# A change to a kernel

A Trainium2 kernel in raw Bass. Each change is traced through the code before it is run; then its result is given, and at the end why.

## The inputs

From the reference program:

~~~python
D_MODEL = 1024
BATCH = 1
SEQ = 512
DEPTH = 2
CHUNK = 64
D_FF = 2816
SSD_WIDTH = D_MODEL // 2
SSD_HEAD_DIM = 64
SSD_HEADS = SSD_WIDTH // SSD_HEAD_DIM
SSD_GROUPS = 2
SSD_STATE = 64
SSD_CONV = 4
SSD_CONV_DIM = SSD_WIDTH + 2 * SSD_GROUPS * SSD_STATE
HG_WIDTH = D_MODEL - SSD_WIDTH
HG_HEADS = 8
HG_VAL_HEAD = HG_WIDTH // HG_HEADS
HG_KEY_HEAD = 64
HG_KEY_DIM = HG_HEADS * HG_KEY_HEAD
HG_CHUNK = 16
D_MIX = SSD_WIDTH + HG_WIDTH
D_PROJ = SSD_WIDTH + SSD_CONV_DIM + SSD_HEADS + 2 * HG_KEY_DIM + 2 * HG_WIDTH
NORM_EPS = 1e-6
kernel_name = "hymba_ssd_hgrn2_macaron_trunk"
_drawn_inputs = setup_inputs
def setup_inputs(seed: int = 0) -> dict:
    key = jax.random.key(seed)
    ks = jax.random.split(key, 24)
    f32 = jnp.float32
    def nrm(k, shape, fan_in):
        return jax.random.normal(k, shape, f32) * (fan_in ** -0.5)
    def gain(k, shape):
        return 1.0 + 0.05 * jax.random.normal(k, shape, f32)
    u = jax.random.uniform(ks[11], (DEPTH, SSD_HEADS), f32)
    dt0 = jnp.exp(u * (jnp.log(0.1) - jnp.log(0.001)) + jnp.log(0.001))
    dt_bias = dt0 + jnp.log(-jnp.expm1(-dt0))
    return {
        "x": jax.random.normal(ks[0], (BATCH, SEQ, D_MODEL), f32),
        "ffn1_norm": gain(ks[1], (DEPTH, D_MODEL)),
        "ffn1_w_gate": nrm(ks[2], (DEPTH, D_MODEL, D_FF), D_MODEL),
        "ffn1_w_up": nrm(ks[3], (DEPTH, D_MODEL, D_FF), D_MODEL),
        "ffn1_w_down": nrm(ks[4], (DEPTH, D_FF, D_MODEL), D_FF),
        "mix_norm": gain(ks[5], (DEPTH, D_MODEL)),
        "w_in": nrm(ks[6], (DEPTH, D_MODEL, D_PROJ), D_MODEL),
        "ssd_conv_w": nrm(ks[7], (DEPTH, SSD_CONV, SSD_CONV_DIM), SSD_CONV),
        "ssd_conv_b": 0.02 * jax.random.normal(ks[8], (DEPTH, SSD_CONV_DIM), f32),
        "ssd_dt_bias": dt_bias,
        "ssd_a_log": jnp.log(jax.random.uniform(ks[9], (DEPTH, SSD_HEADS), f32, 1.0, 16.0)),
        "ssd_d": gain(ks[10], (DEPTH, SSD_HEADS)),
        "ssd_norm_w": gain(ks[12], (DEPTH, SSD_WIDTH)),
        "hg_lb_logits": 0.5 * jax.random.normal(ks[13], (DEPTH, HG_KEY_DIM), f32),
        "hg_norm_w": gain(ks[14], (DEPTH, HG_VAL_HEAD)),
        "w_out": nrm(ks[15], (DEPTH, D_MIX, D_MODEL), D_MIX),
        "ffn2_norm": gain(ks[16], (DEPTH, D_MODEL)),
        "ffn2_w_gate": nrm(ks[17], (DEPTH, D_MODEL, D_FF), D_MODEL),
        "ffn2_w_up": nrm(ks[18], (DEPTH, D_MODEL, D_FF), D_MODEL),
        "ffn2_w_down": nrm(ks[19], (DEPTH, D_FF, D_MODEL), D_FF),
        "final_norm": gain(ks[20], (D_MODEL,)),
    }
def setup_inputs(seed=0):
    import zlib
    import numpy as np
    out = dict(_drawn_inputs(seed))
    spreads = {}
    factors = {'ssd_conv_b': 2.851}
    for name, (base, spread) in spreads.items():
        noise = np.random.default_rng([zlib.crc32(name.encode()), seed]).standard_normal(out[name].shape)
        drawn = base * np.exp(spread * noise) if base else spread * noise
        out[name] = __import__('jax').numpy.asarray(drawn.astype(out[name].dtype))
    for name, factor in factors.items():
        out[name] = (out[name] * factor).astype(out[name].dtype)
    return out
~~~

## The kernel

This version passes the check below. Parts that the changes do not touch are left out, as marked.

~~~python
import numpy as np
import concourse.bass as bass
from concourse import mybir
from concourse.alu_op_type import AluOpType as ALU
from contextlib import ExitStack
F32 = mybir.dt.float32
F32R = mybir.dt.float32r
I32 = mybir.dt.int32
ACT = mybir.ActivationFunctionType
AX = mybir.AxisListType
P = 128
DEPTH = 2
T = 512
TC = T // P
D = 1024
KD = D // P
FF = 2816
NJ = FF // P
SSD_W = 512
GN = 128
NP = 4
HALF = 64
# ... lines 23 to 25 left out
EPS = 1e-6
BIG = 1e38
MAGIC = float(0x5F3759DF)
NS = 4
BW = KD * P
# ... lines 31 to 41 stand in the diff
for _n, (_kind, _) in enumerate(PROJ):
    PBLOCKS += [(_n, 0, 4), (_n, 4, 8)] if _kind == "B" else [(_n, 0, 8)]
# ... lines 44 to 50 left out
CW = WN + 3 * KD
CB = CW + 6 * 4
SN = CB + 6
# ... lines 54 to 59 left out
OLB = LB + NP
# ... lines 61 to 69 stand in the diff
        self.sem, self.per, self.first = sem, per, before + credit + 1
    def upto(self, l, k):
        return l * self.per + (k + self.first)
class Steps:
    def __init__(self, eng, sem):
        self.eng, self.sem, self.base, self.n = eng, sem, 0, 0
    def did(self, ins):
        ins.then_inc(self.sem, 1)
        self.n += 1
    def settle(self):
        self.eng.wait_ge(self.sem, self.base + self.n)
def trunk_kernel(nc, x_in, cols, first_norm, logits, up1, dn1, mix, dtw, up2, dn2, out):
    ctx = ExitStack()
    with ctx:
        def sb(name, shape, dt=F32, at=ctx):
            return at.enter_context(nc.sbuf_tensor(name, shape, dt))
        def ev(name, per=0, before=0, credit=0):
            return Event(ctx.enter_context(nc.semaphore(name)), per, before, credit)
# ... lines 88 to 94 left out
        t1 = sb("t1", [P, T])
        acc = sb("acc", [P, T])
        sq = sb("sq", [P, T])
        g2 = sb("g2", [P, 2, T])
# ... lines 99 to 105 left out
        ident = sb("ident", [P, P])
        ones = sb("ones", [P, P])
# ... lines 108 to 113 stand in the diff
        REGION = 27 * 1024 + 256 + 62 * 1024
        arena = sb("arena", [P, REGION // 4])
        base = nc.sbuf_base - REGION
        def place(name, shape, kib, dt=F32, start=0):
# ... lines 118 to 124 left out
        cf = place("cf", [P, T], 8)
# ... lines 126 to 128 left out
        dts = place("dts", [P, 2, TC, 8], 18)
        wend = place("wend", [P, TC, 8], 18.5)
# ... lines 131 to 133 left out
        def put(name, shape, kib, dt=F32):
            return place(name, shape, kib, dt, S0)
        bf = put("bf", [P, T], 0)
        dtb = put("dtb", [8, T], 2)
        km = put("km", [P, NP, T], 4)
# ... lines 139 to 146 left out
        sm = put("sm", [P, 2, 2, T], 34)
# ... lines 148 to 150 left out
        xde = put("xde", [P, TC, P], 2)
        gs = put("gs", [P, 2, T], 12)
        xs = put("xs", [P, 2, T], 16)
        zs = put("zs", [P, 2, T], 20)
        lm = put("lm", [P, 2, T], 24)
        cx = put("cx", [P, 2, T], 28)
# ... lines 157 to 175 stand in the diff
        full = [ev(f"raw_full{s}") for s in range(NS)]
# ... lines 177 to 186 left out
        x_low = ev("x_low", 3 * KD, KD)
# ... lines 188 to 193 stand in the diff
        hid = ev("hid", 2 * NJ)
# ... lines 195 to 198 left out
        tanh = ev("tanh", len(TANHS))
        tanh_used = ev("tanh_used", len(TANHS), credit=2)
# ... lines 201 to 215 left out
        dt_tok = ev("dt_tok", 1)
# ... lines 217 to 228 left out
        o_done = ev("o_done", NP)
# ... lines 230 to 236 stand in the diff
        hg_low = ev("hg_low", NP)
# ... lines 238 to 245 stand in the diff
        xde_made = ev("xde_made", NP)
        lm_made = ev("lm_made", 2 * NP)
        cx_made = ev("cx_made", 2 * NP)
        s_contrib = ev("s_contrib", NP)
        s_state = ev("s_state", NP)
        y_done = ev("y_done", NP)
# ... lines 252 to 258 stand in the diff
        out_made = ev("out_made")
# ... lines 260 to 298 left out
            def made(ins, n):
                ins.then_inc(consts.sem, 1)
                pool.wait_ge(consts.sem, n)
# ... lines 302 to 330 left out
        def _(act):
# ... lines 332 to 344 left out
            with act.Fori(0, DEPTH) as l:
# ... lines 346 to 374 left out
                def ready(e, k=0):
                    act.wait_ge(e.sem, e.upto(l, k))
                def do(e, out, in_, f, **kw):
                    act.activation(out, in_, f, **kw).then_inc(e.sem, 1)
# ... lines 379 to 384 left out
                def conv_tanh(t):
                    ready(conv, CONVS.index(t))
                    do_tanh(("cv", t), conv_src(t))
                def plain_tanh(kind, p):
                    ready(proj_out, AT[kind, p])
                    do_tanh((kind, p), g2[:, 0, :])
# ... lines 391 to 420 left out
                def hg_out(p):
                    ready(o_done, p)
                    do(o_out, km[:, p, :], bank(7), ACT.Square)
                    do(o_out, b[:, p, :], bank(7), ACT.Copy)
                def ssd_exps(p):
                    for h in range(2):
                        k = 2 * p + h
                        ready(sums, k)
                        if p >= 1:
                            ready(s_state, p - 1)
# ... lines 431 to 438 stand in the diff
                    ready(y_gated, p)
                    if p == 2:
                        ready(group_sum, 0)
                    do(y_sq, sqb[:] if p % 2 else sq[:], y2[:, p % 3, :], ACT.Square)
                def ssd_hi(p):
                    ready(ssd_y, p)
                    do(ssd_high, shi[:, p, :], y2[:, p % 3, :], ACT.Copy)
                def hg_hi(p):
                    ready(hg_y, p)
                    do(hg_high, ohi[:, p, :], b[:, p, :], ACT.Copy)
                for n, (kind, pr) in enumerate(PROJ):
# ... lines 450 to 452 left out
                    if kind == "f":
                        ready(proj_out, n)
                        do(f_exp, km[:, pr, :], g2[:, pr % 2, :], ACT.Exp, scale=-1.0)
# ... lines 456 to 473 stand in the diff
                        p = (n - 9) // 2
# ... lines 475 to 507 stand in the diff
                ffn(1, FFN2, 2 * KD, WN + 2 * KD)
        @block.vector
        def _(dve):
# ... lines 511 to 531 stand in the diff
                dve.wait_ge(x_high.sem, x_high.upto(l, k))
                stt(hlo[:, m, :], x[:, m, :], gain, hhi[:, m, :].bitcast(F32), ALU.mult, ALU.subtract)\
                    .then_inc(x_low.sem, 1)
                dve.wait_ge(x_sq.sem, x_sq.upto(l, k))
                if m == 0:
                    dve.tensor_copy(acc[:], sq[:]).then_inc(x_sum.sem, 1)
                else:
                    dve.wait_ge(x_sum.sem, x_sum.upto(l, k - 1))
# ... lines 540 to 546 stand in the diff
            dve.wait_ge(loaded.sem, 64)
            did(dve.tensor_copy(lt[:, 0, :], lg[:, 0, :]))
# ... lines 549 to 552 left out
            tt(lg[:], lg[:], lt[:, 0:1, :].to_broadcast([P, DEPTH, NP]), ALU.subtract).then_inc(lg_max.sem, 1)
# ... lines 554 to 582 left out
            with dve.Fori(0, DEPTH) as l:
                own.base, own.n = l * DVE_STEPS + ahead, 0
                dve.wait_ge(dve_step, own.base)
                dve.wait_ge(x_low.sem, x_low.upto(l, -1))
                dve.tensor_copy(par[:], par_all[:, l, :]).then_inc(par_set.sem, 1)
                dve.wait_ge(par_set.sem, par_set.upto(l, 0))
                def ready(e, k=0):
                    dve.wait_ge(e.sem, e.upto(l, k))
                def made(e, ins):
                    ins.then_inc(e.sem, 1)
                def alone():
                    settle()
                    did(dve.memset(spare[:], 0.0))
                def col(c):
# ... lines 597 to 602 stand in the diff
                            k = NJ * c + jj
                            dve.wait_ge(blk.sem, blk.upto(l, wb + 2 * jj) + NS * i)
                            made(g_out, tt(g2[:, jj, :], bank(jj), r[:], ALU.mult))
                            dve.wait_ge(blk.sem, blk.upto(l, wb + 2 * jj + 1) + NS * i)
                            made(u_out, tt(u2[:, jj, :], bank(2 + jj), r[:], ALU.mult))
                            dve.wait_ge(u_out.sem, u_out.upto(l, k) + 2 * i)
                            dve.wait_ge(silu_g.sem, silu_g.upto(l, k) + 2 * i)
                            made(hid, tt(u2[:, jj, :], g2[:, jj, :], u2[:, jj, :], ALU.mult))
                            dve.wait_ge(hid_high.sem, hid_high.upto(l, k) + 2 * i)
                            made(hid_low, tt(alo[:, 2 * i + jj, :], u2[:, jj, :],
                                             ahi[:, 2 * i + jj, :].bitcast(F32), ALU.subtract))
                    for m in range(KD):
                        def down(m):
                            ready(blk, wb + UP_BLOCKS + 3 * m + 2)
                            return stt(x[:, m, :], bank(DOWN + m % 2), 0.5, x[:, m, :], ALU.mult, ALU.add)
# ... lines 618 to 624 stand in the diff
                    src = bank(n % 3)
                    if kind == "f":
# ... lines 627 to 638 left out
                def silu(kind, half, dst, e=None):
                    i = TANHS.index(kind)
                    ready(tanh, i)
                    made(tanh_used, stt(dst, th[:, i % 2, :], 1.0, half, ALU.add, ALU.mult))
# ... lines 643 to 650 left out
                def scan_f(p):
                    ready(f_log, p)
                    made(f_sum, dve.tensor_tensor_scan(b[:, p, :], keep16[:], b[:, p, :], 0.0,
                                                       ALU.mult, ALU.add))
# ... lines 655 to 672 left out
                def convolve(t, n):
                    dst = {"B": bf[:], "C": cf[:]}[t] if isinstance(t, str) else xs[:, t % 2, :]
                    i = {"B": CONV_B, "C": CONV_C}.get(t, t)
                    ready(proj_out, n)
                    did(ts(dst, xr[:, n % 2, 0:T], col(CW + 4 * i), col(CB + i), ALU.mult, ALU.add))
                    for k in range(1, 4):
                        settle()
                        ins = stt(dst, xr[:, n % 2, k:T + k], col(CW + 4 * i + k), dst, ALU.mult, ALU.add)
                        if k < 3:
                            did(ins)
                        else:
                            made(conv, ins)
                    ready(conv, CONVS.index(t))
                def conv_out(t):
                    dst = {"B": bf[:], "C": cf[:]}[t] if isinstance(t, str) else xs[:, t % 2, :]
                    silu(("cv", t), dst, dst)
# ... lines 689 to 719 left out
                def hg_scan(p):
                    ready(decay, p)
                    ready(contrib_out, 4 * p + 3)
                    made(state, dve.tensor_tensor_scan(
                        ctr[:].rearrange("p v c -> p (v c)"), dec[:].rearrange("p v c -> p (v c)"),
                        ctr[:].rearrange("p v c -> p (v c)"), 0.0, ALU.mult, ALU.add))
                def ssd_common():
# ... lines 727 to 731 left out
                    made(dt_tok, dve.tensor_copy(dts[:].rearrange("p a c h -> p (a c h)"),
# ... lines 733 to 744 stand in the diff
                                      by_head(dts[:, 0], p), ALU.mult))
# ... lines 746 to 769 stand in the diff
                    gg = slice(HALF * g, HALF * g + HALF)
# ... lines 771 to 784 left out
                def ssd_gate(p):
                    ready(y_done, p)
                    if p == 3:
                        ready(ssd_low, 0)
# ... lines 789 to 808 stand in the diff
                    if p == 3:
                        ready(group_sum, 1)
                    made(hg_low, tt(olo[p][:], b[:, p, :], ohi[:, p, :].bitcast(F32), ALU.subtract))
# ... lines 812 to 818 stand in the diff
                    if kind == "f":
# ... lines 820 to 899 stand in the diff
                ssd_lo(2)
# ... lines 901 to 907 left out
# ... lines 908 to 913 stand in the diff
            for m in range(KD):
                dve.wait_ge(out_turned.sem, m + 1)
                dve.tensor_copy(stage[:, :, m * P:(m + 1) * P], in_tiles(bank(m))).then_inc(out_tok.sem, 1)
        @block.tensor
        def _(pe):
# ... lines 919 to 923 left out
            for m in range(KD):
                pe.wait_ge(x_tile.sem, x_tile.upto(0, m - KD - 2))
# ... lines 926 to 928 left out
                last.then_inc(x_turned.sem, 1)
            def products(dst, q, piece, moving, start, stop):
# ... lines 931 to 933 left out
                mm(dst, whi[:, q, s], ml, start=False, stop=False)
# ... lines 935 to 941 stand in the diff
                def ready(e, k=0):
                    pe.wait_ge(e.sem, e.upto(l, k))
# ... lines 944 to 946 left out
                def ffn(c, wb):
                    ph = 2 * c
                    def up(i, peeled):
                        for jj in range(2):
                            for kind in range(2):
                                q = 2 * jj + kind
                                free = (g_out, u_out)[kind]
                                pe.wait_ge(free.sem, free.upto(l, NJ * c + jj - 2) + 2 * i)
                                pe.wait_ge(split.sem, split.upto(l, wb + q) + NS * i)
                                for k in range(KD):
                                    if peeled and q == 0:
                                        h_ready(ph, k)
                                    last = products(bank(2 * kind + jj), q, k, h_tile(k), k == 0, k == KD - 1)
# ... lines 960 to 965 stand in the diff
                    with pe.Fori(0, 2) as i:
                        for mm4 in range(4):
                            pe.wait_ge(x_tile.sem, x_tile.upto(l, KD * ph + mm4 - 2) + 4 * i)
                            for s, (j0, j1) in enumerate(DN_PIECES):
                                w = wb + UP_BLOCKS + 3 * mm4 + s
                                ready(hid_low, NJ * c + j1 - 1)
                                pe.wait_ge(split.sem, split.upto(l, w) + 12 * i)
# ... lines 973 to 977 left out
                def cols_of(c):
                    return slice(c * P, (c + 1) * P)
                def common():
# ... lines 981 to 989 left out
                    last.then_inc(dt_turned.sem, 1)
                    ready(conv_silu_b, TANHS.index(("cv", "C")))
                    for g in range(2):
                        gg = slice(HALF * g, HALF * g + HALF)
                        for c in range(TC):
                            last = mm(bank(4 + g)[:, cols_of(c)], bf[gg, cols_of(c)], cf[gg, cols_of(c)],
# ... lines 996 to 1001 stand in the diff
# ... lines 1002 to 1008 left out
                    last.then_inc(turned.sem, 1)
# ... lines 1010 to 1020 left out
                def hg_contribs(p):
# ... lines 1022 to 1024 left out
                    for rr in range(4):
                        rows = slice(32 * rr, 32 * rr + 32)
                        for c in range(TC):
                            for h in range(2):
                                hh = slice(HALF * h, HALF * h + HALF)
                                last = mm(bank(3 + rr)[hh, cols_of(c)], kdt[rows, c, hh], vm[rows, c, :, hh],
                                          start=True, stop=True)
                        last.then_inc(contrib.sem, 1)
                def hg_outs(p):
                    ready(state, p)
# ... lines 1035 to 1040 stand in the diff
                            mm(bank(7)[hh, cols_of(c)], vt[:, p % 2, c, hh], sm[:, p % 2, h, cols_of(c)],
# ... lines 1042 to 1046 left out
                    last.then_inc(o_done.sem, 1)
# ... lines 1048 to 1064 left out
                def ssd_contribs(p):
                    gg = slice(HALF * (p // 2), HALF * (p // 2) + HALF)
                    ready(xde_made, p)
                    if p:
                        ready(s_state, p - 1)
                    for c in range(TC - 1):
                        last = mm(bank(6)[gg, cols_of(c)], bt[:, c, gg], xde[:, c, :], start=True, stop=True)
                    last.then_inc(s_contrib.sem, 1)
                def ssd_outs(p):
                    gg = slice(HALF * (p // 2), HALF * (p // 2) + HALF)
                    ready(s_state, p)
# ... lines 1076 to 1085 stand in the diff
                            mm(bank(7)[hh, cols_of(c)], xdt[:, c, hh], lm[:, h, cols_of(c)],
                               start=c == 0, stop=False, skip_group_check=True)
                        for c in range(1, TC):
                            last = mm(bank(7)[hh, cols_of(c)], st[gg, c, hh], cx[gg, h, cols_of(c)],
                                      start=False, stop=c == TC - 1, skip_group_check=True)
# ... lines 1091 to 1114 stand in the diff
                    if k0 == 0:
                        ready(proj_out, n - 3)
                    for k in range(k0, k1):
                        if n == 0:
                            h_ready(1, k)
                        last = products(bank(n % 3), w % NS, k - k0, h_tile(k), k == 0, k == KD - 1)
                    last.then_inc(blk.sem, 1)
                    if k1 < KD:
# ... lines 1123 to 1152 stand in the diff
                        if m == 0:
                            if k < NP:
                                ready(ssd_low, k)
                            else:
                                ready(hg_low, k - NP)
                        moving = ((shi[:, k, :], slo[:, k, :]) if k < NP
# ... lines 1159 to 1172 stand in the diff
                    ready(x_tile, KD + m - 2)
                    out_products(m, SOON)
# ... lines 1175 to 1180 stand in the diff
                    last = pe.transpose(bank(m)[:, c * P:(c + 1) * P], ont[:, m, c * P:(c + 1) * P], ident[:])
                last.then_inc(out_turned.sem, 1)
# ... lines 1183 to 1232 left out
~~~

## The check

Each version is built for the chip and then run in the instruction-level simulator with its race detector on. The run must end, and the outputs must be finite and agree with the reference within bounds. A version can fail by a data race, a semaphore race, a deadlock, NaN or inf, wrong values, a read of memory that it has not written, or a refusal by the build. The simulator fills memory that was never written with NaN and refuses most reads of bytes that still belong to an earlier tile.

## Change 1, to the kernel above

~~~diff
--- before.py
+++ after.py
@@ -31,11 +31,12 @@
 UP_BLOCKS = 2 * NJ
 DN_PIECES = [(0, 8), (8, 15), (15, 22)]
 DN_BLOCKS = KD * len(DN_PIECES)
-PROJ = ([("f", p) for p in range(NP)] + [("dt", 0), ("B", 0), ("C", 0)]
+PROJ = ([("f", 0), ("f", 1), ("B", 0), ("f", 2), ("dt", 0), ("f", 3), ("C", 0)]
         + [(k, p) for p in range(NP) for k in ("q", "i")]
-        + [("g", 0), ("g", 1)]
+        + [("g", 0)]
         + [(k, p) for p in range(NP) for k in ("xs", "z")]
-        + [("g", 2), ("g", 3)])
+        + [("g", 1), ("g", 2), ("g", 3)])
+Q0, X0 = 7, 16
 NPROJ = len(PROJ)
 AT = {kp: n for n, kp in enumerate(PROJ)}
 PBLOCKS = []
@@ -61,9 +62,9 @@
 NEGA = OLB + NP
 NCOL = NEGA + 1
 CONV_B, CONV_C = 4, 5
-TANHS = ([("cv", "B"), ("cv", "C")] + [("q", p) for p in range(NP)] + [("g", 0), ("g", 1)]
-         + [x for p in range(NP) for x in (("cv", p), ("z", p))] + [("g", 2), ("g", 3)])
-DVE_STEPS = 150
+TANHS = ([("cv", "B"), ("cv", "C")] + [("q", p) for p in range(NP)] + [("g", 0)]
+         + [x for p in range(NP) for x in (("cv", p), ("z", p))] + [("g", 1), ("g", 2), ("g", 3)])
+DVE_STEPS = 158
 CONVS = ["B", "C", 0, 1, 2, 3]
 class Event:
     def __init__(self, sem, per=0, before=0, credit=0):
@@ -108,6 +109,10 @@
         causal = sb("causal", [P, P])
         block16 = sb("block16", [P, P])
         keep16 = sb("keep16", [P, T])
+        rt = sb("rt", [P, TC])
+        rht = sb("rht", [P, TC, 8])
+        rgt = sb("rgt", [P, TC])
+        ntn = sb("ntn", [P, 2, TC * 8])
         parity = sb("parity", [P, 2])
         par8 = sb("par8", [P, 2, 4])
         headsum = sb("headsum", [P, NP * 8])
@@ -157,19 +162,17 @@
         st = put("st", [P, TC, P], 32)
         y2 = put("y2", [P, 3, T], 34)
         sqb = put("sqb", [P, T], 58)
-        rh = put("rh", [8, T], 60)
         shi = put("shi", [P, NP, T], 42, F32R)
         slo = put("slo", [P, NP, T], 50, F32R)
         ohi = put("ohi", [P, NP, T], 4, F32R)
         olo = [put(f"olo{p}", [P, T], kib, F32R) for p, kib in enumerate((40, 2, 60, 58))]
         eh = u2
-        rg = g2[:, 1, :]
         ps = ctx.enter_context(nc.psum_tensor("ps", [P, 8, T], F32))
         def bank(i):
             return ps[:, i, :]
         def in_tiles(ap):
             return ap.rearrange("p (c t) -> p c t", c=TC)
-        DOWN, NORM = 4, 6
+        DOWN, NORM, GROUP = 4, 6, (7, 6)
         loaded = ev("loaded")
         stored = ev("stored")
         consts = ev("consts")
@@ -188,6 +191,8 @@
         x_sq = ev("x_sq", 3 * KD, KD)
         x_sum = ev("x_sum", 3 * KD, KD)
         norm_sum = ev("norm_sum", 3)
+        norm_rms = ev("norm_rms", 3)
+        norm_spread = ev("norm_spread", 3)
         g_out = ev("g_out", 2 * NJ, credit=2)
         u_out = ev("u_out", 2 * NJ, credit=2)
         silu_g = ev("silu_g", 2 * NJ)
@@ -230,7 +235,7 @@
         o_out = ev("o_out", 2 * NP)
         head_sum = ev("head_sum", 1)
         head_norm = ev("head_norm", 1)
-        head_rms = ev("head_rms", NP)
+        head_spread = ev("head_spread", 2 * NP)
         head_used = ev("head_used", NP)
         hg_y = ev("hg_y", NP)
         hg_high = ev("hg_high", NP)
@@ -238,8 +243,9 @@
         x_tok = ev("x_tok", NP)
         sums = ev("sums", 2 * NP)
         sums_exp = ev("sums_exp", 2 * NP)
-        to_end = ev("to_end", 2 * NP)
-        to_end_exp = ev("to_end_exp", 2 * NP)
+        last_sums = ev("last_sums", 1)
+        to_end = ev("to_end", 1)
+        to_end_exp = ev("to_end_exp", 1)
         seg = ev("seg", 2 * NP)
         seg_exp = ev("seg_exp", 2 * NP)
         xdt_made = ev("xdt_made", NP)
@@ -252,7 +258,8 @@
         y_gated = ev("y_gated", NP)
         y_sq = ev("y_sq", NP)
         group_sum = ev("group_sum", 2)
-        group_read = ev("group_read", 2)
+        group_norm = ev("group_norm", 2)
+        group_spread = ev("group_spread", 2)
         ssd_y = ev("ssd_y", NP)
         ssd_high = ev("ssd_high", NP)
         ssd_low = ev("ssd_low", NP)
@@ -431,8 +438,6 @@
                         do(sums_exp, eh[:, h, :], bank(4 + h), ACT.Exp)
                     for h in range(2):
                         k = 2 * p + h
-                        ready(to_end, k)
-                        do(to_end_exp, wend[:, :, k], wend[:, :, k], ACT.Exp)
                         ready(seg, k)
                         do(seg_exp, lm[:, h, :], lm[:, h, :], ACT.Exp)
                 def ssd_sq(p):
@@ -456,18 +461,19 @@
                     if kind == "dt":
                         ready(dt_abs)
                         do(dt_exp, acb[:], acb[:], ACT.Exp)
+                    if kind == "B":
+                        conv_tanh("B")
+                    if kind == "C":
                         for p in range(NP):
                             ready(f_gate, p)
                             do(f_log, b[:, p, :], b[:, p, :], ACT.Ln)
                         ready(dt_exp)
                         do(dt_log, acb[:], acb[:], ACT.Ln, bias=1.0)
-                    if kind == "C":
-                        conv_tanh("B")
-                    if n == 7:
                         conv_tanh("C")
+                    if n == Q0:
                         plain_tanh("q", 0)
                         hg_exps(0)
-                    if n == 8:
+                    if n == Q0 + 1:
                         ready(b_turned)
                         do(b_tok, bt[:].rearrange("p c n -> p (c n)"), bank(3), ACT.Copy)
                     if n in (9, 11, 13):
@@ -475,33 +481,37 @@
                         plain_tanh("q", p + 1)
                         hg_copies(p)
                         hg_exps(p + 1)
-                    if n in (15, 16):
-                        plain_tanh("g", n - 15)
+                    if n == 10:
+                        ready(to_end)
+                        do(to_end_exp, wend[:], wend[:], ACT.Exp)
                     if n == 15:
+                        plain_tanh("g", 0)
                         hg_copies(3)
                     if n in (10, 12, 14, 16):
                         hg_contrib((n - 10) // 2)
-                    if n in (12, 14, 16, 18):
+                    if n in (12, 14, 16):
                         hg_out((n - 12) // 2)
+                    if kind == "xs":
+                        conv_tanh(pr)
                     if kind == "z":
                         plain_tanh("z", pr)
-                    if n in (19, 21, 23, 25):
-                        ssd_exps((n - 19) // 2)
-                    if n in (21, 23, 25):
-                        ssd_sq((n - 21) // 2)
-                    if kind == "xs":
-                        conv_tanh(pr)
-                    if n in (25, 26):
-                        plain_tanh("g", n - 23)
-                    if n in (22, 24):
-                        hg_hi((n - 22) // 2)
-                for p in (0, 1):
-                    ssd_hi(p)
-                for p in (2, 3):
-                    hg_hi(p)
-                ssd_sq(3)
-                for p in (2, 3):
-                    ssd_hi(p)
+                        if pr == 0:
+                            hg_out(3)
+                        ssd_exps(pr)
+                        if pr:
+                            ssd_sq(pr - 1)
+                    if n == 20:
+                        hg_hi(0)
+                    if kind == "g" and pr:
+                        plain_tanh("g", pr)
+                        if pr == 2:
+                            ssd_hi(0)
+                            ssd_hi(1)
+                        hg_hi(pr)
+                        if pr == 2:
+                            ssd_sq(3)
+                ssd_hi(2)
+                ssd_hi(3)
                 for m in range(KD):
                     hi(OUT0 + m + NS)
                     residual(l, KD + m, par[:, WN + KD + m:WN + KD + m + 1])
@@ -511,21 +521,23 @@
             own = Steps(dve, dve_step)
             did, settle = own.did, own.settle
             tt, ts, stt = dve.tensor_tensor, dve.tensor_scalar, dve.scalar_tensor_tensor
-            def rsqrt(dst, src, scale, read=None):
-                n = dst.shape[0]
-                ms, tmp = t1[0:n, :], acc[0:n, :]
-                if read is None:
-                    did(ts(ms, src, scale, EPS, ALU.mult, ALU.add))
+            def rsqrt(e, dst, src, scale):
+                n = src.shape[1]
+                ms, tmp = ntn[:, 0, 0:n], ntn[:, 1, 0:n]
+                did(ts(ms, src, scale, EPS, ALU.mult, ALU.add))
+                settle()
+                did(ts(dst.bitcast(I32), ms.bitcast(I32), -0.5, MAGIC, ALU.mult, ALU.add))
+                for step in range(3):
                     settle()
-                did(ts(dst.bitcast(I32), ms.bitcast(I32), -0.5, MAGIC, ALU.mult, ALU.add))
-                settle()
-                for _ in range(3):
                     did(stt(tmp, dst, -0.5, dst, ALU.mult, ALU.mult))
                     settle()
                     did(tt(tmp, tmp, ms, ALU.mult))
                     settle()
-                    did(stt(dst, tmp, 1.5, dst, ALU.add, ALU.mult))
-                    settle()
+                    ins = stt(dst, tmp, 1.5, dst, ALU.add, ALU.mult)
+                    if step < 2:
+                        did(ins)
+                    else:
+                        ins.then_inc(e.sem, 1)
             def residual(l, k, gain, update):
                 m = k % KD
                 update(m).then_inc(x_tile.sem, 1)
@@ -540,7 +552,10 @@
                     tt(acc[:], acc[:], sq[:], ALU.add).then_inc(x_sum.sem, 1)
             def norm(l, ph):
                 dve.wait_ge(norm_sum.sem, norm_sum.upto(l, ph))
-                rsqrt(r[:], bank(NORM), 1.0 / D)
+                rsqrt(norm_rms, rt[:], bank(NORM)[:, 0:TC], 1.0 / D)
+            def norm_copy(l, ph):
+                dve.wait_ge(norm_spread.sem, norm_spread.upto(l, ph))
+                did(dve.tensor_copy(r[:], bank(NORM)))
             for e, n in ((g_out, 2), (u_out, 2), (proj_out, 3), (x_tile, 2), (tanh_used, 2)):
                 for _ in range(n):
                     dve.sem_inc(e.sem, 1)
@@ -597,6 +612,7 @@
                     return par[:, c:c + 1]
                 def ffn(c, wb, k0, gain0):
                     norm(l, 2 * c)
+                    norm_copy(l, 2 * c)
                     alone()
                     with dve.Fori(0, NJ // 2) as i:
                         for jj in range(2):
@@ -618,7 +634,6 @@
                         residual(l, k0 + m, col(gain0 + m), down)
                 ffn(0, 0, 0, WN)
                 norm(l, 1)
-                settle()
                 def evac(n):
                     kind, p = PROJ[n]
                     ready(blk, LAST_BLOCK[n])
@@ -733,12 +748,22 @@
                                                  bank(6)[:, 0:2 * TC * 8]))
                 def by_head(ap, p):
                     return ap[:, :, 2 * p:2 * p + 2].unsqueeze(3).to_broadcast([P, TC, 2, HALF])
+                def ends():
+                    ready(last_sums)
+                    made(to_end, tt(wend[:], bank(7)[:, 0:TC * 8].rearrange("p (c h) -> p c h", c=TC), dts[:, 1],
+                                    ALU.subtract))
+                def end_weights():
+                    ready(to_end_exp)
+                    did(tt(wend[:], wend[:], dts[:, 0], ALU.mult))
                 def ssd_main(p):
                     g = p // 2
                     gg = slice(HALF * g, HALF * g + HALF)
                     xtok = bank(3).rearrange("p (c h n) -> p c h n", c=TC, h=2)
                     ready(x_tok, p)
-                    ready(dt_tok)
+                    if p == 0:
+                        settle()
+                    made(xde_made, tt(xde[:].rearrange("p c (h n) -> p c h n", h=2), xtok,
+                                      by_head(wend[:], p), ALU.mult))
                     if p:
                         ready(y_done, p - 1)
                     made(xdt_made, tt(xdt[:].rearrange("p c (h n) -> p c h n", h=2), xtok,
@@ -746,24 +771,17 @@
                     for h in range(2):
                         k = 2 * p + h
                         ready(sums_exp, k)
-                        acc_t = in_tiles(bank(4 + h))
-                        ac_s = dts[:, 1, :, k]
-                        made(to_end, tt(wend[:, :, k], acc_t[:, :, P - 1], ac_s, ALU.subtract))
-                        did(tt(in_tiles(lm[:, h, :]), acc_t,
-                               ac_s.unsqueeze(2).to_broadcast([P, TC, P]), ALU.subtract))
-                        settle()
-                        made(seg, ts(lm[:, h, :], lm[:, h, :], 0.0, None, ALU.min))
+                        for c in range(TC):
+                            ins = ts(lm[:, h, c * P:(c + 1) * P], in_tiles(bank(4 + h))[:, c, :],
+                                     dts[:, 1, c, k:k + 1], 0.0, ALU.subtract, ALU.min)
+                            if c < TC - 1:
+                                did(ins)
+                            else:
+                                made(seg, ins)
                     for h in range(2):
-                        k = 2 * p + h
-                        ready(to_end_exp, k)
-                        did(tt(wend[:, :, k], wend[:, :, k], dts[:, 0, :, k], ALU.mult))
-                    settle()
-                    made(xde_made, tt(xde[:].rearrange("p c (h n) -> p c h n", h=2), xtok,
-                                      by_head(wend[:], p), ALU.mult))
+                        made(cx_made, tt(cx[gg, h, :], cf[gg, :], eh[gg, h, :], ALU.mult))
                     for h in range(2):
-                        k = 2 * p + h
-                        made(cx_made, tt(cx[gg, h, :], cf[gg, :], eh[gg, h, :], ALU.mult))
-                        ready(seg_exp, k)
+                        ready(seg_exp, 2 * p + h)
                         made(lm_made, tt(in_tiles(lm[:, h, :]), in_tiles(lm[:, h, :]), cbm[:, g], ALU.mult))
                 def ssd_states(p):
                     g = p // 2
@@ -789,20 +807,21 @@
                     did(stt(y2[:, p % 3, :], xs[:, p % 2, :], col(DC + p), bank(7), ALU.mult, ALU.add))
                     settle()
                     made(y_gated, tt(y2[:, p % 3, :], y2[:, p % 3, :], zs[:, p % 2, :], ALU.mult))
-                def group_mean(g, bk):
+                def group_rsqrt(g):
                     ready(group_sum, g)
-                    made(group_read, ts(t1[:], bank(bk), 1.0 / (SSD_W // 2), EPS, ALU.mult, ALU.add))
-                    ready(group_read, g)
+                    rsqrt(group_norm, rgt[:], bank(GROUP[g])[:, 0:TC], 1.0 / (SSD_W // 2))
                 def ssd_norm(p):
-                    made(ssd_y, stt(y2[:, p % 3, :], y2[:, p % 3, :], col(SN + p), rg, ALU.mult, ALU.mult))
+                    ready(group_spread, p // 2)
+                    made(ssd_y, stt(y2[:, p % 3, :], y2[:, p % 3, :], col(SN + p), bank(7), ALU.mult, ALU.mult))
                 def ssd_lo(p):
                     ready(ssd_high, p)
                     made(ssd_low, tt(slo[:, p, :], y2[:, p % 3, :], shi[:, p, :].bitcast(F32), ALU.subtract))
                 def hg_norm(p, bk):
-                    ready(head_rms, p)
+                    ready(head_spread, 2 * p + 1)
                     made(head_used, stt(b[:, p, :], b[:, p, :], col(HN), bank(bk), ALU.mult, ALU.mult))
                     ready(head_used, p)
                 def hg_gate(p):
+                    ready(tanh_used, TANHS.index(("g", p)))
                     made(hg_y, tt(b[:, p, :], b[:, p, :], gs[:, p % 2, :], ALU.mult))
                 def hg_lo(p):
                     ready(hg_high, p)
@@ -812,7 +831,7 @@
                 did(dve.memset(xr[:, :, 0:3], 0.0))
                 did(dve.memset(dec[:, :, 0:1], 0.0))
                 did(dve.memset(ctr[:, :, 0:1], 0.0))
-                did(dve.memset(sm[:].rearrange("p a h t -> p (a h t)"), 0.0))
+                norm_copy(l, 1)
                 settle()
                 for n, (kind, pr) in enumerate(PROJ):
                     evac(n)
@@ -820,80 +839,82 @@
                         gate_f(pr)
                     if kind == "dt":
                         dt_first()
-                    if n == 5:
+                    if kind in ("B", "C"):
+                        convolve(kind, n)
+                    if kind == "B":
+                        conv_out("B")
+                    if kind == "C":
+                        for p in range(NP):
+                            scan_f(p)
                         dt_rest()
-                        scan_f(0)
-                        scan_f(1)
-                    if n == 6:
-                        convolve("B", 5)
-                        scan_f(2)
-                        scan_f(3)
-                        conv_out("B")
-                    if n == 7:
-                        convolve("C", 6)
+                        conv_out("C")
+                    if n == Q0:
                         hg_dist(0)
-                        conv_out("C")
                         hg_q(0)
-                    if n == 8:
+                    if n == Q0 + 1:
                         hg_k(0)
                         ssd_common()
+                        did(dve.memset(sm[:].rearrange("p a h t -> p (a h t)"), 0.0))
                     if n in (9, 11, 13):
                         p = (n - 9) // 2
+                        if p == 0:
+                            ends()
                         hg_mask(p)
                         hg_dist(p + 1)
                         hg_q(p + 1)
                     if n in (10, 12, 14):
                         p = (n - 10) // 2
                         hg_k(p + 1)
+                        if p == 0:
+                            end_weights()
                         hg_scan(p)
                     if n == 15:
                         hg_mask(3)
-                    if kind == "g" and pr < 2:
                         ready(proj_out, n)
-                        silu(("g", pr), g2[:, 0, :], gs[:, pr, :])
-                    if n == 16:
-                        hg_scan(3)
-                    if n in (21, 23, 25):
-                        ssd_gate((n - 21) // 2)
-                    if n in (19, 21, 23, 25):
-                        ssd_main((n - 19) // 2)
+                        silu(("g", 0), g2[:, 0, :], gs[:, 0, :])
                     if kind == "xs":
                         convolve(pr, n)
+                        if pr == 0:
+                            hg_scan(3)
                         conv_out(pr)
-                    if kind == "z":
                         if pr:
                             ssd_states(pr - 1)
+                        if pr == 1:
+                            ready(head_sum)
+                            rsqrt(head_norm, rht[:].rearrange("p c h -> p (c h)"), bank(7)[:, 0:TC * 8], 1.0 / HALF)
+                        if pr == 2:
+                            hg_norm(0, 3)
+                            hg_gate(0)
+                            hg_lo(0)
+                        if pr == 3:
+                            group_rsqrt(0)
+                            hg_norm(1, 3)
+                    if kind == "z":
                         ready(proj_out, n)
                         silu(("z", pr), g2[:, 0, :], zs[:, pr % 2, :])
-                    if n == 20:
-                        ready(head_sum)
-                        rsqrt(rh[:], bank(7)[0:8, :], 1.0 / HALF)
-                        made(head_norm, dve.tensor_copy(rh[:], rh[:]))
-                    if n in (22, 24):
-                        p = (n - 22) // 2
-                        hg_norm(p, 3)
-                        hg_gate(p)
-                        if p == 0:
-                            hg_lo(p)
-                    if n in (25, 26):
+                        if pr:
+                            ssd_gate(pr - 1)
+                        ssd_main(pr)
+                    if kind == "g" and pr in (1, 2):
                         ready(proj_out, n)
                         silu(("g", pr), g2[:, 0, :], gs[:, pr % 2, :])
-                group_mean(0, 7)
-                ssd_states(3)
-                hg_lo(1)
-                rsqrt(rg, None, None, read=True)
-                ssd_norm(0)
-                ssd_norm(1)
-                hg_norm(2, 3)
-                hg_gate(2)
-                hg_norm(3, 4)
+                        if pr == 1:
+                            ssd_states(3)
+                        hg_gate(pr)
+                        if pr == 1:
+                            hg_lo(1)
+                            hg_norm(2, 3)
+                            hg_norm(3, 4)
+                            ssd_norm(0)
+                            ssd_norm(1)
+                        else:
+                            ssd_lo(0)
+                            ssd_lo(1)
+                            hg_lo(2)
+                            ssd_gate(3)
+                group_rsqrt(1)
+                silu(("g", 3), g2[:, 0, :], gs[:, 1, :])
                 hg_gate(3)
-                ssd_lo(0)
-                ssd_lo(1)
-                ssd_gate(3)
-                hg_lo(2)
-                group_mean(1, 6)
-                rsqrt(rg, None, None, read=True)
                 ssd_norm(2)
                 ssd_norm(3)
                 hg_lo(3)
@@ -908,6 +929,8 @@
                 assert own.n == DVE_STEPS, own.n
             own.base, own.n = ahead + DEPTH * DVE_STEPS, 0
             norm(DEPTH, 0)
+            norm_copy(DEPTH, 0)
+            settle()
             for m in range(KD):
                 stt(ont[:, m, :], x[:, m, :], par[:, WN + 2 * KD + m:WN + 2 * KD + m + 1], r[:],
                     ALU.mult, ALU.mult).then_inc(out_made.sem, 1)
@@ -935,7 +958,17 @@
                 return mm(dst, wlo[:, q, s], mh, start=False, stop=stop)
             def norm_products(l, ph):
                 pe.wait_ge(x_sum.sem, x_sum.upto(l, KD * ph - 1))
-                mm(bank(NORM), ones[:], acc[:], start=True, stop=True).then_inc(norm_sum.sem, 1)
+                for c in range(TC):
+                    last = mm(bank(NORM)[:, c:c + 1], acc[:, c * P:(c + 1) * P], ones[:, 0:1],
+                              start=True, stop=True)
+                last.then_inc(norm_sum.sem, 1)
+            def spread(e, dst, rms):
+                for c in range(TC):
+                    last = mm(dst[:, c * P:(c + 1) * P], rms(c), ident[:], start=True, stop=True)
+                last.then_inc(e.sem, 1)
+            def norm_spreads(l, ph):
+                pe.wait_ge(norm_rms.sem, norm_rms.upto(l, ph))
+                spread(norm_spread, bank(NORM), lambda c: rt[:, c:c + 1].to_broadcast([P, P]))
             def h_tile(k):
                 return hhi[:, k, :], hlo[:, k, :]
             with pe.Fori(0, DEPTH) as l:
@@ -960,6 +993,8 @@
                                 last.then_inc(blk.sem, 1)
                                 if peeled and q == 0:
                                     norm_products(l, ph)
+                                if peeled and q == 1:
+                                    norm_spreads(l, ph)
                     up(0, True)
                     with pe.Fori(1, NJ // 2) as i:
                         up(i, False)
@@ -996,6 +1031,10 @@
                                       start=True, stop=True)
                         last.then_inc(cb.sem, 1)
                 conv_silu_b = tanh_used
+                def chunk_ends():
+                    ready(dt_tok)
+                    mm(bank(7)[:, 0:TC * 8], ident[:, P - 1:P].to_broadcast([P, P]),
+                       dts[:, 1].rearrange("p c h -> p (c h)"), start=True, stop=True).then_inc(last_sums.sem, 1)
                 def hg_turn(p):
                     ready(hmul, 4 * p + 3)
                     if p == 0:
@@ -1035,6 +1074,8 @@
                     ready(hmul, 4 * p + 1)
                     if p:
                         ready(o_out, 2 * p - 1)
+                    else:
+                        ready(to_end)
                     for h in range(2):
                         hh = slice(HALF * h, HALF * h + HALF)
                         for c in range(TC):
@@ -1076,10 +1117,12 @@
                     ready(lm_made, 2 * p + 1)
                     if p == 0:
                         ready(head_norm)
-                    elif p == 3:
-                        ready(group_read, 0)
+                    elif p == 1:
+                        ready(y_gated, 0)
+                    elif p == 2:
+                        ready(group_norm, 0)
                     else:
-                        ready(y_gated, p - 1)
+                        ready(ssd_y, 1)
                     for h in range(2):
                         hh = slice(HALF * h, HALF * h + HALF)
                         for c in range(TC):
@@ -1091,24 +1134,30 @@
                     last.then_inc(y_done.sem, 1)
                 def head_sums():
                     ready(o_out, 2 * NP - 1)
-                    for p in range(NP):
-                        last = mm(bank(7)[0:8, :], headsum[:, 8 * p:8 * p + 8], km[:, p, :],
-                                  start=p == 0, stop=p == NP - 1)
+                    for c in range(TC):
+                        for p in range(NP):
+                            last = mm(bank(7)[:, 8 * c:8 * c + 8], km[:, p, cols_of(c)], headsum[:, 8 * p:8 * p + 8],
+                                      start=p == 0, stop=p == NP - 1)
                     last.then_inc(head_sum.sem, 1)
-                def head_spread(p, bk):
+                def head_spreads(p, bk):
                     ready(head_norm)
-                    ready(xde_made, p + 1 if p < 3 else 3)
+                    ready(xde_made, min(p + 1, 3))
+                    ready(xdt_made, min(p + 1, 3))
+                    ready(seg, 2 * min(p + 1, 3) + 1)
                     for h in range(2):
-                        k = 2 * p + h
-                        last = mm(bank(bk)[HALF * h:HALF * h + HALF, :], ident[0:8, k:k + 1].to_broadcast([8, HALF]),
-                                  rh[:], start=True, stop=True)
-                    last.then_inc(head_rms.sem, 1)
-                def group_sums(g, bk):
+                        spread(head_spread, bank(bk)[HALF * h:HALF * h + HALF, :],
+                               lambda c: rht[:, c, 2 * p + h:2 * p + h + 1].to_broadcast([P, HALF]))
+                def group_sums(g):
                     ready(y_sq, 2 * g + 1)
-                    if g == 0:
-                        ready(y_gated, 2)
-                    mm(bank(bk), ones[:], sq[:], start=True, stop=False)
-                    mm(bank(bk), ones[:], sqb[:], start=False, stop=True).then_inc(group_sum.sem, 1)
+                    for c in range(TC):
+                        dst = bank(GROUP[g])[:, c:c + 1]
+                        mm(dst, sq[:, cols_of(c)], ones[:, 0:1], start=True, stop=False)
+                        last = mm(dst, sqb[:, cols_of(c)], ones[:, 0:1], start=False, stop=True)
+                    last.then_inc(group_sum.sem, 1)
+                def group_spreads(g):
+                    ready(group_norm, g)
+                    ready(y_gated, 2 + g)
+                    spread(group_spread, bank(7), lambda c: rgt[:, c:c + 1].to_broadcast([P, P]))
                 for i, (n, k0, k1) in enumerate(PBLOCKS):
                     w = MIX0 + i
                     ready(split, w)
@@ -1123,30 +1172,36 @@
                         continue
                     if n == 0:
                         norm_products(l, 1)
+                    if n == 1:
+                        norm_spreads(l, 1)
                     if n == 8:
                         common()
+                    if n == 9:
+                        chunk_ends()
                     if n in (9, 11, 13, 15):
                         hg_turn((n - 9) // 2)
                     if n in (10, 12, 14, 16):
                         hg_contribs((n - 10) // 2)
                     if n in (11, 13, 15, 17):
                         hg_outs((n - 11) // 2)
-                    if n in (20, 22, 24, 26):
-                        if n == 26:
-                            group_sums(0, 7)
-                        ssd_outs((n - 20) // 2)
+                    if n in (19, 21, 23, 25):
+                        ssd_outs((n - 19) // 2)
+                    if n in (17, 19, 21, 23):
+                        ssd_turn((n - 17) // 2)
                     if n in (18, 20, 22, 24):
-                        ssd_turn((n - 18) // 2)
-                    if n in (19, 21, 23, 25):
-                        ssd_contribs((n - 19) // 2)
-                    if n == 19:
+                        ssd_contribs((n - 18) // 2)
+                    if n == 18:
                         head_sums()
-                    if n in (21, 23):
-                        head_spread((n - 21) // 2, 3)
-                    if n == 25:
-                        head_spread(2, 3)
-                        head_spread(3, 4)
-                SOON, LATE = (0, 1, 4, 5, 6, 7), (2, 3)
+                    if n == 20:
+                        head_spreads(0, 3)
+                    if n == 22:
+                        group_sums(0)
+                        head_spreads(1, 3)
+                    if n == 24:
+                        head_spreads(2, 3)
+                        head_spreads(3, 4)
+                        group_spreads(0)
+                SOON, LATE = (0, 1, 4, 5, 6), (7, 2, 3)
                 def out_products(m, ks):
                     w = OUT0 + m
                     for k in ks:
@@ -1159,14 +1214,15 @@
                                   else (ohi[:, k - NP, :], olo[k - NP][:]))
                         last = products(bank(DOWN + m % 2), w % NS, k, moving, k == SOON[0], k == LATE[-1])
                     return last
+                group_sums(1)
+                ready(head_used, 3)
                 for m in (0, 1):
                     ready(split, OUT0 + m)
                     ready(x_tile, KD + m - 2)
-                    out_products(m, SOON[:-1])
+                    out_products(m, SOON)
                     if m == 0:
-                        group_sums(1, 6)
+                        group_spreads(1)
                 for m in (0, 1):
-                    out_products(m, SOON[-1:])
                     out_products(m, LATE).then_inc(blk.sem, 1)
                 for m in range(2, KD):
                     ready(split, OUT0 + m)
@@ -1175,6 +1231,7 @@
                     out_products(m, LATE).then_inc(blk.sem, 1)
                 ffn(1, FFN2)
             norm_products(DEPTH, 0)
+            norm_spreads(DEPTH, 0)
             for m in range(KD):
                 pe.wait_ge(out_made.sem, m + 1)
                 for c in range(TC):
~~~

### Trace

1. Hunks in order.
- PROJ becomes f0 f1 B f2 dt f3 C (0–6), q/i pairs (7–14), g0 (15), xs/z pairs (16–23), g1–g3 (24–26). TANHS follows, and DVE_STEPS goes 150→158.
- New SBUF: `rt`, `rht`, `rgt`, `ntn`. `rh` and `rg` go. GROUP is banks 7 and 6.
- Events: `norm_rms`, `norm_spread`, `head_spread`, `last_sums`, `group_norm`, `group_spread`. `to_end` and `to_end_exp` become one per layer.
- ACT: order moves, with one `to_end_exp` over all of `wend`.
- DVE: `rsqrt` on token-major columns, `norm_copy`, `ends`, `end_weights`, a reordered `ssd_main`, group and head norms, and the `sm` memset moved to n=8.
- PE: column sums with `ones[:, 0:1]`, `spread`, `chunk_ends`, new n for the ssd and head calls, new SOON/LATE.

2. Does `assert own.n == DVE_STEPS` hold? Old rsqrts: 3 norms at 11, head 11, two group at 10, total 64. New `rsqrt` does 2+3+3+2=10 `did` calls: 3×(10+1)+10+20=63, so −1. In `ssd_main` the old count was 4 per p (16). The new one is 3 per h, 24 in all, so +8. `end_weights` gives +1. The `sm` memset only moves. The sum is +8, so 158 holds.

3. Arithmetic of the transposed sums. `mm(bank(NORM)[:, c:c+1], acc[:, c*P:(c+1)*P], ones[:, 0:1])` gives out[t,0] = the sum over partitions of acc[·,t]. `spread` gives out[m,n] = Σk rms[k]·ident[k,n] = rms[n], the old layout. For heads, lhsT `km[:, p, cols]` and rhs `headsum[:, 8p:8p+8]` accumulate over p inside one c. The start for c=1 clears written-bits, not data, as the Trainium skill's PSUM page says, and c=0 is already complete. `chunk_ends` picks row 127 of `dts[:, 1]`, which is the old `acc_t[:, :, P - 1]`. The values agree.

4. New names: `rt`, `rht` and `rgt` are written by `rsqrt` before `norm_rms`, `head_norm` and `group_norm` release PE. The spans of `ntn` used, n=4 or 32, are written before being read. Could the next `rsqrt` overwrite `ntn` under the previous final `stt`, which `did` does not count? Between any two stands a wait on a spread that follows that `stt`'s event. Growth is 16+128+16+256=416 bytes.

5. Norm in the ffn: PE sends sums after q=0 and spreads after q=1. DVE waits norm_sum, then norm_spread, before any `g_out`. Does q=1 need a `u_out` that DVE has not reached? Its wait is for jj−2, met by the credit of 2 or by the previous ffn. In the mixer, n=1 waits proj_out −2, again credit in layer 0 and the previous layer's evacuations in layer 1. `norm_copy(l, 1)` is followed by `settle()` before `evac(0)`. The final norm has its own `settle()`.

6. Early projections. DVE n=2 convolves B and waits on ACT n=2 `conv_tanh("B")`, which in its printed lines waits only on `conv`. At n=6 ACT runs f_log 0–3 (f_gate(3) came at n=5), dt_log, then C's tanh. DVE runs convolve, scans, `dt_rest`, `conv_out("C")` in matching order. B and C now both use xr slot 0 (2%2 and 6%2), but B's last tap is awaited by `ready(conv, …)` before `evac(6)`. Tanh order on ACT and DVE equals TANHS: B, C, q0–3, g0, cv0, z0, …, g1–g3.

7. `wend`: PE n=9 writes bank 7 after dt_tok. DVE n=9 reads it and signals `to_end`. `hg_outs(0)` at n=11 waits `to_end` before writing bank 7. ACT n=10 takes the exp, DVE n=10 multiplies, and `ssd_main(0)` does `settle()` before reading. Closed.

8. `ssd_main` now signals xde_made first, so that event no longer covers the bank 4/5 reads. May `ssd_turn(p)` overwrite banks 3–5 too soon? At PE n=19, `ssd_outs(0)` precedes `ssd_turn(1)` and waits `lm_made` 1, after both seg writes and xdt; likewise at 21 and 23. `head_spreads` adds xdt_made and seg waits. Closed by `ready(lm_made, 2 * p + 1)`.

9. Four `ts` writes fill `lm[:, h]`, and only the fourth carries `seg`. The skill's PSUM page calls the VectorE queue strict FIFO, and an engine-attached increment fires on completion. ACT reads after the last of four same-shape in-order instructions. The Trainium skill warns of same-engine reads without a semaphore, but the reader here is another engine behind a semaphore. The operand form, PSUM input, [P,1] pointer and immediate, is legal. A small doubt stays.

10. Bank 7 in sequence: `hg_outs(3)` → ACT o_out 7 → head_sums (n=18) → DVE read → head_norm → `ssd_outs(0)` → y_gated 0 → `ssd_outs(1)` → y_gated 1 → y_sq 1 → group_sums(0) (n=22) → group_norm 0 → `ssd_outs(2)` (n=23) → y_gated 2 → group_spreads(0) (n=24) → ssd_y 1 → `ssd_outs(3)` (n=25) → y_gated 3 → group_spreads(1). Each arrow is a printed wait. Bank 6 for group 1 follows s_state 3 through y_gated 3. Bank 4 is freed by `ready(head_used, 3)` before out products.

11. Tail for a cycle. DVE n=25: silu g2, `hg_gate(2)`, `ssd_lo(0)`, `ssd_lo(1)`, `hg_lo(2)`, `ssd_gate(3)`. ACT n=25: tanh, `ssd_hi(0)`, `ssd_hi(1)`, `hg_hi(2)`, `ssd_sq(3)`; the orders match. PE then does group_sums(1), SOON (0,1,4,5,6) whose lows come from n=20–25, and group_spreads(1), which needs group_norm 1, DVE's next act. DVE's g3 silu feeds ACT `hg_hi(3)`, then `ssd_hi(2)` and `ssd_hi(3)`. LATE waits last. No cycle.

12. Overlays. `xde` and `olo1` share 2–4 KiB: `ssd_states(3)` precedes `hg_lo(1)`. `olo3` and `sqb`: the group_sum 1 wait remains. y2 slot 0 is reused at p=3 after ssd_low 0. xs and zs slots alternate, with gate(p) before convolve(p+2) and silu z(p+2).

13. `convolve(0, 16)` now writes xs at 16–18 KiB after blk 16 only, while PE `hg_contribs(3)` may still read `kdt` and `vm`; before, evac(17) followed those products. Likewise zs at 20–22 is written at n=17 beside `hg_outs(3)`. Do those bytes coincide? The placements of the hg buffers are left out, so it stays open. By contrast `lm` waits x_tok, behind `hg_outs(3)`.

14. The `sm` memset at n=8 has no `settle()` of its own before `hg_mask(0)`, whose lines are left out. Both writes are on VectorE, and whether a wait stands between them lies in the left-out lines; the PE reader waits on the later mask. No printed fault.

15. Weighing: step count, banks and wait order all close. The riskiest new accesses are the early xs and zs writes of step 13, which no printed line settles. For the bank 7 reuse, `ready(ssd_y, 1)` and `ready(y_gated, 2 + g)` close it. The forecast is a pass, with a race on the hidden overlay as the main alternative.

Verdict before the run: it passes the check (chance of passing: 66 in 100).

### Result

The version passed the check.

## Why change 1 passed

A near version failed with a data race:

~~~text
RaceCondition: Single-core race (core 0)
READ(gs_78) without proper synchronization with prior op WRITE(gs_78) which is DVE instruction #439, but this READ is only synchronized with DVE instructions through #438.
Prior Instruction I-3430 : DVE TensorScalarPtr wait:S[tanh]>=R[DVE_tmp_3383] out=[dt.float32@gs_78_set:[[1024, 128], [1, 512]]] in=[dt.float32@th_61_set:[[1024, 128], [1, 512]], 1, dt.float32@g2_set:[[1024, 128], [1, 512]]] op0=AluOpType.add reverse0=False op1=AluOpType.mult reverse1=False apply_transpose=False is_tensor_scalar_addr=False is_scalar_tensor_tensor=True is_tensor_tensor_scan=False negate_second_output=False  update:S[tanh_used]++1
[cut]
~~~

From that version to this one:

~~~diff
--- before.py
+++ after.py
@@ -822,4 +822,5 @@
                     ready(head_used, p)
                 def hg_gate(p):
+                    ready(tanh_used, TANHS.index(("g", p)))
                     made(hg_y, tt(b[:, p, :], b[:, p, :], gs[:, p % 2, :], ALU.mult))
                 def hg_lo(p):
~~~

The easiest place to break is the gate of the HGRN heads. The change puts `silu(("g", pr), g2[:, 0, :], gs[:, pr % 2, :])` directly before `hg_gate(pr)` for `pr == 2`, and puts the same pair for g3 after `group_rsqrt(1)`. `silu` writes `gs` on VectorE; `hg_gate` reads `gs[:, p % 2, :]` on VectorE. The writer's only increment is on `tanh_used`.

`ready(tanh_used, TANHS.index(("g", p)))` makes the reader wait for that increment. The indices are 15, 16 and 17 of 18 for g1 to g3.

The near version differs by that line alone. Its message names the pair's writer: the op that is `add` then `mult` on `th` and `g2` and updates `tanh_used`, instruction #439, with the read synchronized only through #438. The head is likely g2; the message does not name it.

The deciding rule is in the message and in the Trainium skill's Vector engine page: the drain between VectorE operations does not make a same-engine read after write safe. In the earlier kernel, for g2 and g3, `ready(group_read, g)` waited on a later VectorE instruction before either gate.

The trace in hindsight. The forecast was right, but no step reached the `gs` read. Step 11 lists "silu g2, `hg_gate(2)`" only for order and never asks what the second waits on. Step 15 is false in "The riskiest new accesses are the early xs and zs writes": the near version's race is on `gs`, closed by the added `ready(tanh_used, …)`. Step 9 named the same-engine hazard but applied it only to `lm`.

The counts recompute: 158 steps, 416 bytes, and the bank 7 chain. Step 6's "waits only on `conv`" rests on the left-out `do_tanh`, and steps 13 and 14 on left-out placements and `hg_mask`. The pass settles the doubts of steps 9, 13 and 14 for the checker; the chip was not run.

To carry over. When a reordering puts a VectorE producer right before its VectorE consumer, check that the consumer still waits on something that proves the producer complete, such as the producer's own semaphore, because work that used to stand between them may have carried the wait.
